# A change to a kernel

A Trainium2 kernel in Tile. Each change is traced through the code before it is run; then its result is given, and at the end why.

## The inputs

From the reference program:

~~~python
D_MODEL = 1024
BATCH = 1
SEQ = 512
DEPTH = 2
HEAD_DIM = 64
ATTN_WIDTH = D_MODEL // 2
CONV_WIDTH = D_MODEL - ATTN_WIDTH
N_ATTN_HEADS = ATTN_WIDTH // HEAD_DIM
N_CONV_GROUPS = CONV_WIDTH // HEAD_DIM
IN_PROJ_WIDTH = 3 * ATTN_WIDTH + 3 * CONV_WIDTH
CONV_K = 3
ROPE_DIM = HEAD_DIM // 4
ROPE_THETA = 500000.0
DILATED_BRANCHES = ((128, 1), (512, 4), (2048, 16))
FFN_HIDDEN = ((8 * D_MODEL // 3 + 255) // 256) * 256
RMS_EPS = 1e-6
NEG_INF = -1e30
kernel_name = "hybrid_dilated_attn_shortconv_encoder"
_drawn_inputs = setup_inputs
def setup_inputs(seed: int = 0) -> dict:
    key = jax.random.key(seed)
    ks = jax.random.split(key, 16)
    f32 = jnp.float32
    def gain(k, shape):
        return 1.0 + 0.02 * jax.random.normal(k, shape, f32)
    x = jax.random.normal(ks[0], (BATCH, SEQ, D_MODEL), f32)
    offsets = jax.random.randint(ks[1], (BATCH, 1), 0, 1024, dtype=jnp.int32)
    positions = (jnp.arange(SEQ, dtype=jnp.int32)[None, :] + offsets).astype(jnp.int32)
    return {
        "x": x,
        "positions": positions,
        "pre_mix_norm": gain(ks[2], (DEPTH, D_MODEL)),
        "w_in": jax.random.normal(ks[3], (DEPTH, D_MODEL, IN_PROJ_WIDTH), f32) * D_MODEL ** -0.5,
        "conv_w": jax.random.normal(ks[4], (DEPTH, CONV_K, CONV_WIDTH), f32) * CONV_K ** -0.5,
        "attn_out_norm": gain(ks[5], (DEPTH, ATTN_WIDTH)),
        "conv_out_norm": gain(ks[6], (DEPTH, CONV_WIDTH)),
        "w_out": jax.random.normal(ks[7], (DEPTH, D_MODEL, D_MODEL), f32) * D_MODEL ** -0.5,
        "post_mix_norm": gain(ks[8], (DEPTH, D_MODEL)),
        "pre_ffn_norm": gain(ks[9], (DEPTH, D_MODEL)),
        "w_gate_up": jax.random.normal(ks[10], (DEPTH, D_MODEL, 2 * FFN_HIDDEN), f32) * D_MODEL ** -0.5,
        "w_down": jax.random.normal(ks[11], (DEPTH, FFN_HIDDEN, D_MODEL), f32) * FFN_HIDDEN ** -0.5,
        "post_ffn_norm": gain(ks[12], (DEPTH, D_MODEL)),
    }
def setup_inputs(seed=0):
    import zlib
    import numpy as np
    out = dict(_drawn_inputs(seed))
    spreads = {}
    factors = {'attn_out_norm': 3.064, 'conv_out_norm': 3.359, 'post_ffn_norm': 3.426}
    for name, (base, spread) in spreads.items():
        noise = np.random.default_rng([zlib.crc32(name.encode()), seed]).standard_normal(out[name].shape)
        drawn = base * np.exp(spread * noise) if base else spread * noise
        out[name] = __import__('jax').numpy.asarray(drawn.astype(out[name].dtype))
    for name, factor in factors.items():
        out[name] = (out[name] * factor).astype(out[name].dtype)
    return out
~~~

## The kernel

This version passes the check below.

~~~python
from contextlib import ExitStack
import numpy as np
import concourse.bass as bass
import concourse.tile as tile
from concourse import mybir
from concourse._compat import with_exitstack
from concourse.masks import make_identity
F32 = mybir.dt.float32
F32R = mybir.dt.float32r
I32 = mybir.dt.int32
AF = mybir.ActivationFunctionType
ALU = mybir.AluOpType
PSUM = bass.MemoryType.PSUM
P = 128
S = 512
D = 1024
DEPTH = 2
NT = S // P
KT = D // P
FFN = 2816
MT = FFN // P
NCHUNK = 49
EPS = 1e-6
MAGIC = 12582912.0
C_ATT, C_CNV, C_TAP, C_PRE, C_FRQ = 0, 4, 8, 20, 28
NCOL = 36
RAW_AHEAD, LOOK, WBUFS = 2, 2, 4
POOL_CHUNKS = (0, 1, 2, 3, 4, 5, 16, 17, 18, 48)
NDIRECT = 8
PACE = (1, 2)
LAG = 2
START, BG = 6, 2
TURN, TURN_GU, TURN_D, TURN_ROT = 4, 6, 3, 6
LOADS = "f0 w0 f1 w1 p0 f2 w2 f3 w3 f4 w4 f5 w5 f6 w6 f7 w7 x0 x1 x2 x3".split()
FIRST = ["f0 w0 f1 w1 r", "f2 w2", "f3 w3", "f4 w4", "f5 w5", "f6 w6 f7 w7 r", "n0 n1", "n2 n3 i"]
WARM = 12
def _pi_parts():
    two_pi = 2.0 * np.pi
    parts = []
    rest = two_pi
    for _ in range(2):
        m, e = np.frexp(rest)
        p = np.ldexp(np.floor(np.ldexp(m, 11)), int(e) - 11)
        parts.append(float(p))
        rest -= p
    parts.append(float(np.float32(rest)))
    return parts
@with_exitstack
def encoder(ctx: ExitStack, tc: tile.TileContext, x, xT, pos, mask, cols, rows, w, out):
    nc = tc.nc
    cpool = ctx.enter_context(tc.tile_pool(name="cpool", bufs=1))
    sb = ctx.enter_context(tc.tile_pool(name="sb", bufs=1))
    ps = ctx.enter_context(tc.tile_pool(name="ps", bufs=1, space=PSUM))
    uid = [0]
    def nm(base):
        uid[0] += 1
        return f"{base}_{uid[0]}"
    def big(shape, dt=F32):
        return sb.tile(shape, dt, tag="big", bufs=11, name=nm("big"))
    def tmp(shape, dt=F32):
        return sb.tile(shape, dt, tag="tmp", bufs=4, name=nm("tmp"))
    def row(shape, dt=F32):
        return sb.tile(shape, dt, tag="row", bufs=3, name=nm("row"))
    def mid(shape, dt=F32):
        return sb.tile(shape, dt, tag="mid", bufs=3, name=nm("mid"))
    def small(n, dt=F32):
        return sb.tile([P, n], dt, tag="small", bufs=24, name=nm("small"))
    def bank(tag):
        return ps.tile([P, 512], F32, tag=tag, bufs={"acc": 4, "att": 3, "pv": 1}[tag], name=nm(tag))
    raws = {}
    def load_raw(i, c=0, d=1024):
        if i not in raws:
            raws[i] = sb.tile([P, 1024], F32, tag="raw", bufs=RAW_AHEAD + 1, name=nm("raw"))
        nc.sync.dma_start(raws[i][:, c:d], w[i // 2][:, (i % 2) * 1024 + c:(i % 2) * 1024 + d])
    tc.keep_in_program_order(nc.scalar.preload_act_table_set("trig_and_small"))
    col_sb = cpool.tile([P, DEPTH, NCOL], F32, tag="cols", name="col_sb")
    nc.scalar.dma_start(col_sb, cols)
    x_sb = [cpool.tile([P, D], F32, tag=f"x{t}", name=f"x{t}") for t in range(NT)]
    x_f = [big([P, 4, S]) for _ in range(2)]
    pos_sb = cpool.tile([P, NT], I32, tag="pos", name="pos_sb")
    for o in LOADS:
        i = int(o[1])
        if o[0] == "x":
            nc.sync.dma_start(x_sb[i], x[i * P:(i + 1) * P, :])
        elif o[0] == "f":
            nc.sync.dma_start(x_f[i // 4][:, i % 4, :], xT[i])
        elif o[0] == "w":
            load_raw(i // 2, i % 2 * 512, i % 2 * 512 + 512)
        else:
            nc.sync.dma_start(pos_sb, pos)
    def load_row(l, i):
        g = sb.tile([P, D], F32, tag="gain", bufs=2, name=nm("gain"))
        nc.sync.dma_start(g, rows[l, i].partition_broadcast(P))
        return g
    ident = cpool.tile([P, P], F32, tag="ident", name="ident")
    make_identity(nc, ident)
    mask_sb = cpool.tile([P, 896], F32, tag="mask", name="mask_sb")
    eps_sb = cpool.tile([P, 1], F32, tag="eps", name="eps_sb")
    nc.gpsimd.memset(eps_sb, EPS)
    ones = cpool.tile([P, 2], F32, tag="ones", name="ones")
    nc.gpsimd.memset(ones, 1.0)
    blank = tmp([P, P])
    nc.vector.memset(blank, 0.0)
    def warm_up():
        b = bank("att")
        for _ in range(WARM):
            nc.tensor.matmul(b[:, :P], blank, blank, start=True, stop=True)
    halves = {}
    def new_half(i):
        hi = sb.tile([P, 1024], F32R, tag="wh", bufs=WBUFS, name=nm("wh"))
        lo = sb.tile([P, 1024], F32R, tag="wl", bufs=WBUFS, name=nm("wl"))
        halves[i] = (hi, lo)
        return hi, lo
    def split_half(i):
        if i >= 2 * DEPTH * NCHUNK or i in halves:
            return
        for k in range(i, min(i + RAW_AHEAD, 2 * DEPTH * NCHUNK - 1) + 1):
            if k not in raws:
                load_raw(k)
        hi, lo = new_half(i)
        on_pool = (i // 2) % NCHUNK in POOL_CHUNKS
        nc.scalar.copy(hi, raws[i])
        (nc.gpsimd if on_pool else nc.vector).tensor_sub(lo, raws[i], hi.bitcast(F32))
    def take(n, h, keep=None):
        i = 2 * n + h
        keep = i if keep is None else keep
        for k in range(i, min(i + LOOK, keep + WBUFS - 1) + 1):
            split_half(k)
        return halves[i]
    def mm3(o, sh, sl, mh, ml, start, stop):
        nc.tensor.matmul(o, sh, mh, start=start, stop=False)
        nc.tensor.matmul(o, sh, ml, start=False, stop=False)
        nc.tensor.matmul(o, sl, mh, start=False, stop=stop)
    def mean_part(s, n):
        u = small(1)
        v = small(1)
        nc.vector.tensor_scalar(u, s, 1.0 / n, EPS, op0=ALU.mult, op1=ALU.add)
        nc.vector.tensor_scalar(v, u, -0.5, None, op0=ALU.mult)
        return u, v
    def rsqrt_mean(s, n, k=1, part=None):
        v = small(k)
        y = small(k)
        t = small(k)
        u0, v0 = (eps_sb, -0.5 * EPS) if part is None else part
        nc.scalar.activation(y, s, AF.Ln, scale=1.0 / n, bias=u0)
        nc.vector.tensor_scalar(v, s, -0.5 / n, v0, op0=ALU.mult, op1=ALU.add)
        nc.scalar.activation(y, y, AF.Exp, scale=-0.5)
        r = small(k)
        if k == 1:
            nc.vector.scalar_tensor_tensor(t, y, v, y, op0=ALU.mult, op1=ALU.mult)
        else:
            nc.vector.tensor_mul(t, y, y)
            nc.vector.tensor_mul(t, t, v)
        nc.vector.scalar_tensor_tensor(r, t, 1.5, y, op0=ALU.add, op1=ALU.mult)
        return r
    def log_table():
        tc.keep_in_program_order(nc.scalar.preload_act_table_set("natural_log_exp_and_others"))
    def new_hT():
        return [[big([P, 4, S], F32R) for _ in range(2)] for _ in range(2)]
    def normed(t, gain):
        h = mid([P, D])
        ss = small(1)
        nc.scalar.activation(h, x_sb[t], AF.Square, accum_out=ss)
        r = rsqrt_mean(ss, D)
        nc.vector.scalar_tensor_tensor(h, x_sb[t], r, gain, op0=ALU.mult, op1=ALU.mult)
        return h
    def transposed(t, h, hT, tag):
        for g in range(2):
            b = bank(tag)
            for k in range(4):
                nc.tensor.transpose(b[:, k * P:(k + 1) * P], h[:, (4 * g + k) * P:(4 * g + k + 1) * P], ident)
            b4 = b.rearrange("p (k t) -> p k t", k=4)
            hi = hT[0][g][:, :, t * P:(t + 1) * P]
            lo = hT[1][g][:, :, t * P:(t + 1) * P]
            nc.scalar.copy(hi, b4)
            nc.vector.tensor_sub(lo, b4, hi.bitcast(F32))
    def pair_part(n, accs, hT, c0, c1, step=None, keep=None):
        for kt in range(KT):
            hi, lo = take(n, kt // 4, keep)
            for m in range(2):
                b = (kt % 4) * 256 + m * P
                mm3(accs[m][:, c0:c1], hi[:, b:b + P], lo[:, b:b + P], hT[0][kt // 4][:, kt % 4, c0:c1],
                    hT[1][kt // 4][:, kt % 4, c0:c1], kt == 0, kt == KT - 1)
            if step is not None:
                step()
    def pair_full(n, hT, step=None):
        accs = [bank("acc"), bank("acc")]
        pair_part(n, accs, hT, 0, S, step)
        return accs
    angles = []
    def rotary_values():
        posf = small(NT)
        nc.gpsimd.tensor_copy(posf, pos_sb)
        ang = cpool.tile([P, NT, 8], F32, tag="ang", name="ang")
        for t in range(NT):
            nc.gpsimd.tensor_scalar(ang[:, t, :], col_sb[:, 0, C_FRQ:C_FRQ + 8], posf[:, t:t + 1], None, op0=ALU.mult)
        a = ang.rearrange("p t f -> p (t f)")
        k = small(32)
        kc = small(32)
        m = small(32)
        nc.gpsimd.tensor_scalar(k, a, float(1.0 / (2 * np.pi)), MAGIC, op0=ALU.mult, op1=ALU.add)
        nc.gpsimd.tensor_scalar(k, k, -MAGIC, None, op0=ALU.add)
        nc.gpsimd.tensor_scalar(kc, k, 1.0 / 2048.0, MAGIC, op0=ALU.mult, op1=ALU.add)
        nc.gpsimd.tensor_scalar(kc, kc, -MAGIC, 2048.0, op0=ALU.add, op1=ALU.mult)
        nc.gpsimd.tensor_sub(k, k, kc)
        parts = _pi_parts()
        for c in parts:
            for kk in (kc, k):
                nc.gpsimd.tensor_scalar(m, kk, -c, None, op0=ALU.mult)
                nc.gpsimd.tensor_add(a, a, m)
        nc.gpsimd.tensor_scalar(k, a, float(1.0 / (2 * np.pi)), MAGIC, op0=ALU.mult, op1=ALU.add)
        nc.gpsimd.tensor_scalar(k, k, -MAGIC, None, op0=ALU.add)
        for c in parts:
            nc.gpsimd.tensor_scalar(m, k, -c, None, op0=ALU.mult)
            nc.gpsimd.tensor_add(a, a, m)
        yield
        lim = 3.1415925
        nc.gpsimd.tensor_scalar(a, a, lim, -lim, op0=ALU.min, op1=ALU.max)
        sn = cpool.tile([P, NT, 8], F32, tag="sn", name="sn")
        cs = cpool.tile([P, NT, 8], F32, tag="cs", name="cs")
        nc.scalar.activation(sn, ang, AF.Sin)
        nc.vector.scalar_tensor_tensor(a, a, -1.0, a, op0=ALU.mult, op1=ALU.max)
        nc.gpsimd.tensor_scalar(a, a, -1.0, float(np.pi / 2), op0=ALU.mult, op1=ALU.add)
        nc.scalar.activation(cs, ang, AF.Sin)
        log_table()
        angles.extend((cs, sn))
        yield
    def rotary_tables(cs, sn, inv):
        tabs = []
        for which in range(3):
            nat = mid([P, NT, P])
            nc.gpsimd.memset(nat, float(which != 1))
            if which == 2:
                for t in range(NT):
                    nc.vector.tensor_scalar(nat[:, t, :], nat[:, t, :], inv[:, 2 * t:2 * t + 1], None, op0=ALU.mult)
            src = sn if which else cs
            for hd in range(2 if which < 2 else 0):
                lo8 = nat[:, :, hd * 64:hd * 64 + 8]
                hi8 = nat[:, :, hd * 64 + 8:hd * 64 + 16]
                if which:
                    nc.vector.tensor_scalar(lo8, src, -1.0, None, op0=ALU.mult)
                else:
                    nc.vector.tensor_copy(lo8, src)
                nc.vector.tensor_copy(hi8, src)
            b = bank("att")
            for t in range(NT):
                nc.tensor.transpose(b[:, t * P:(t + 1) * P], nat[:, t, :], ident)
            if which < 2:
                tab = cpool.tile([P, S], F32, tag=f"rot{which}", name=f"rot{which}")
            else:
                inv2 = sb.tile([P, D], F32, tag="gain", bufs=2, name=nm("gain"))[:, :S]
                tab = inv2
            nc.scalar.copy(tab, b)
            tabs.append(tab)
        both = sb.tile([P, D], F32, tag="gain", bufs=2, name=nm("gain"))
        scaled = [both[:, :S], both[:, S:]]
        for k in range(2):
            nc.vector.tensor_mul(scaled[k], tabs[k], inv2)
        nc.vector.tensor_mul(inv2, inv2, inv2)
        return tabs[:2], scaled, inv2
    SWAP = [(i + 8) % 16 if i < 16 else i for i in range(32)]
    def rope_split(accs, tabs, qk, kl):
        half = [slice(0, 64), slice(64, 128)]
        for i in range(2):
            rot = tmp([P, S])
            swp = tmp([P, S])
            nc.vector.tensor_mul(rot, accs[i], tabs[0])
            yield
            nc.vector.stream_shuffle(swp, accs[i], SWAP)
            yield
            nc.vector.tensor_mul(swp, swp, tabs[1])
            yield
            nc.vector.tensor_add(rot, rot, swp)
            yield
            for hd in range(2):
                own, other = half[hd], half[1 - hd]
                hi = qk[own, 2 * i + hd, :]
                nc.scalar.copy(hi, rot[own])
                if i == 1:
                    nc.scalar.copy(qk[other, 2 + hd, :], rot[own])
                lo = kl[own] if i == 1 else qk[other, hd, :]
                nc.vector.tensor_sub(lo, rot[own], hi.bitcast(F32))
                yield
    def finish_merged(src, idx, gcol, merged, kt, sq):
        hi = merged[kt // 2][:, kt % 2, 0, :]
        lo = merged[kt // 2][:, kt % 2, 1, :]
        nc.scalar.activation(hi, src, AF.Copy, scale=gcol)
        nc.vector.scalar_tensor_tensor(lo, src, gcol, hi.bitcast(F32), op0=ALU.mult, op1=ALU.subtract)
        if idx == 0:
            nc.scalar.activation(sq, src, AF.Square)
        else:
            t = tmp([P, S])
            nc.scalar.activation(t, src, AF.Square)
            nc.gpsimd.tensor_add(sq, sq, t)
    background = []
    def run_background(n=None):
        while background and n != 0:
            try:
                next(background[0])
                n = None if n is None else n - 1
            except StopIteration:
                background.pop(0)
    def attention(l, qks, V, merged, sq):
        state = {"tail": None}
        def scores(pair, qt, hd):
            r = slice(hd * 64, hd * 64 + 64)
            qk, kl = qks[pair]
            q0 = qt * P
            sc = bank("att")
            nc.tensor.matmul(sc, qk[:, hd, q0:q0 + P], qk[:, 2 + hd, :], start=True, stop=False)
            nc.tensor.matmul(sc, qk[r, hd, q0:q0 + P], kl[r, :], start=False, stop=True)
            sm = row([P, S])
            least = small(1)
            off = 384 - P * qt
            nc.vector.tensor_tensor_reduce(sm, sc, mask_sb[:, off:off + S], -0.125, 3e38,
                                           op0=ALU.add, op1=ALU.min, accum_out=least)
            den = small(1)
            nc.scalar.activation(sm, sm, AF.Exp, bias=least, scale=-1.0, accum_out=den)
            rden = small(1)
            nc.vector.reciprocal(rden, den)
            nc.vector.tensor_scalar(sm, sm, rden, None, op0=ALU.mult)
            return sm
        def turned(sm, dst):
            tp = bank("att")
            for k in range(NT):
                nc.tensor.transpose(tp[:, k * P:(k + 1) * P], sm[:, k * P:(k + 1) * P], ident)
            nc.scalar.copy(dst, tp.rearrange("p (k q) -> p k q", k=NT))
        def weighted(pair, half, PT, o):
            for k in range(NT):
                for hd in range(2):
                    hc = (2 * pair + hd) * 64
                    nc.tensor.matmul(o[hd * 64:hd * 64 + 64, half * 256:half * 256 + 256],
                                     V[:, k, hc:hc + 64], PT[hd][:, k, :], start=k == 0, stop=k == NT - 1)
            if half == 1:
                finish_merged(o, pair, col_sb[:, l, C_ATT + pair:C_ATT + pair + 1], merged, pair, sq)
        waiting = []
        o = None
        for pair in range(4):
            for half in range(2):
                PT = None
                for qi in range(2):
                    for hd in range(2):
                        sm = scores(pair, 2 * half + qi, hd)
                        yield
                        if len(waiting) >= LAG:
                            waiting.pop(0)()
                            yield
                        if PT is None:
                            PT = [mid([P, NT, 2 * P]) for _ in range(2)]
                            if half == 0:
                                o = bank("pv")
                        def stage(sm=sm, dst=PT[hd][:, :, qi * P:(qi + 1) * P], last=qi == 1 and hd == 1,
                                  a=(pair, half, PT, o)):
                            turned(sm, dst)
                            if last:
                                state["tail"] = a
                        waiting.append(stage)
                        if state["tail"] is not None and not (qi == 0 and hd == 0):
                            weighted(*state["tail"])
                            state["tail"] = None
                            yield
        while waiting:
            waiting.pop(0)()
            yield
        weighted(*state["tail"])
    def conv_tile(i, u, b, c, merged, l, sq):
        tap = col_sb[:, l, C_TAP + 3 * i:C_TAP + 3 * i + 3]
        z = tmp([P, S])
        nc.vector.tensor_mul(z, c, u)
        yield
        y = tmp([P, S])
        nc.vector.tensor_scalar(y, z, tap[:, 1:2], None, op0=ALU.mult)
        yield
        nc.vector.scalar_tensor_tensor(y[:, 1:], z[:, :S - 1], tap[:, 0:1], y[:, 1:], op0=ALU.mult, op1=ALU.add)
        yield
        nc.vector.scalar_tensor_tensor(y[:, :S - 1], z[:, 1:], tap[:, 2:3], y[:, :S - 1], op0=ALU.mult, op1=ALU.add)
        yield
        nc.vector.tensor_mul(y, y, b)
        yield
        finish_merged(y, i, col_sb[:, l, C_CNV + i:C_CNV + i + 1], merged, 4 + i, sq)
    def row_scales(sq, tag, inv=None):
        b = bank(tag)
        for t in range(NT):
            nc.tensor.matmul(b[:, 2 * t:2 * t + 2], sq[:, t * P:(t + 1) * P], ones, start=True, stop=True)
        s = small(8)
        nc.vector.tensor_copy(s, b[:, 0:8])
        if inv is None:
            return rsqrt_mean(s, 512, 8)
        for _ in range(2):
            nc.vector.tensor_mul(s, s, inv)
        r = rsqrt_mean(s, 512, 8)
        nc.vector.tensor_mul(r, r, inv)
        return r
    def first_values(hT, V):
        inv = cpool.tile([P, 2 * NT], F32, tag="inv", name="inv")
        accs = [bank("acc") for _ in range(NT)]
        rotary = rotary_values()
        ss = small(NT)
        with tc.manual_schedule(engines={mybir.EngineType.Activation, mybir.EngineType.DVE}):
            for kt in range(KT):
                for o in FIRST[kt].split():
                    if o == "r":
                        next(rotary)
                        continue
                    if o == "i":
                        r = rsqrt_mean(ss, D, NT)
                        for k in range(2):
                            nc.vector.tensor_copy(inv[:, k::2], r)
                        continue
                    i = int(o[1])
                    if o[0] == "f":
                        src = x_f[i // 4][:, i % 4, :]
                        g = col_sb[:, 0, C_PRE + i:C_PRE + i + 1]
                        hi = hT[0][i // 4][:, i % 4, :]
                        nc.scalar.activation(hi, src, AF.Copy, scale=g)
                        nc.vector.scalar_tensor_tensor(hT[1][i // 4][:, i % 4, :], src, g, hi.bitcast(F32),
                                                       op0=ALU.mult, op1=ALU.subtract)
                    elif o[0] == "w":
                        hi, lo = halves[i // 2] if i // 2 in halves else new_half(i // 2)
                        c = slice(i % 2 * 512, i % 2 * 512 + 512)
                        nc.scalar.copy(hi[:, c], raws[i // 2][:, c])
                        nc.vector.tensor_sub(lo[:, c], raws[i // 2][:, c], hi[:, c].bitcast(F32))
                    else:
                        nc.scalar.activation(mid([P, D]), x_sb[i], AF.Square, accum_out=ss[:, i:i + 1])
                hi, lo = halves[kt // 2]
                c = (kt % 2) * 512
                for t in range(NT):
                    mm3(accs[t], hT[0][kt // 4][:, kt % 4, t * P:(t + 1) * P],
                        hT[1][kt // 4][:, kt % 4, t * P:(t + 1) * P], hi[:, c:c + 512], lo[:, c:c + 512],
                        kt == 0, kt == KT - 1)
            for t in range(NT):
                nc.scalar.activation(V[:, t, :], accs[t], AF.Copy, scale=inv[:, 2 * t:2 * t + 1])
        return inv
    def in_proj_attention(l, hT, h, tables):
        base = l * NCHUNK
        V = big([P, NT, S])
        accs = [None] * NT
        def values(t, g, turn=None):
            if accs[t] is None:
                accs[t] = bank("acc")
            for kt in range(4 * g, 4 * g + 4):
                if turn is not None and kt == 4 + TURN // 2:
                    transposed(turn, h[turn], hT, "acc")
                hi, lo = take(base + g, (kt % 4) // 2, 2 * base if t < NT - 1 else None)
                c = (kt % 2) * 512
                mm3(accs[t], hT[0][g][:, kt % 4, t * P:(t + 1) * P], hT[1][g][:, kt % 4, t * P:(t + 1) * P],
                    hi[:, c:c + 512], lo[:, c:c + 512], kt == 0, kt == KT - 1)
            if g == 1:
                nc.scalar.copy(V[:, t, :], accs[t])
        inv = None
        if l == 0:
            inv = first_values(hT, V)
            nc.sync.dma_start(mask_sb, mask)
        else:
            for o in [(0, 0), (0, 1, 2), (1, 0), (1, 1, 3), (2, 0), (2, 1), (3, 0), (3, 1)]:
                values(*o)
        qks = [None] * 4
        merged = [None] * 4
        sq_a = sb.tile([P, S], F32, tag="sqa", bufs=1, name=nm("sqa"))
        sq_c = sb.tile([P, S], F32, tag="sqc", bufs=1, name=nm("sqc"))
        att = attention(l, qks, V, merged, sq_a)
        count = [0]
        def advance():
            for _ in range(PACE[count[0] % len(PACE)]):
                next(att, None)
            run_background(BG)
            count[0] += 1
        made = []
        for j in range(4):
            if j == 1:
                merged[0:2] = [big([P, 2, 2, S], F32R) for _ in range(2)]
            seen = [0]
            def step():
                seen[0] += 1
                if l == 0 and j == 0 and seen[0] == TURN_ROT:
                    made.extend(rotary_tables(*angles, inv))
                if j > 1 or (j == 1 and seen[0] > START):
                    advance()
                elif j == 1:
                    run_background(BG)
            accs = pair_full(base + 2 + j, hT, step)
            if l == 0 and j == 0:
                tables, scaled, inv2 = made
            qk = big([P, 4, S], F32R)
            kl = sb.tile([P, S], F32R, tag="kl", bufs=3, name=nm("kl"))
            background.append(rope_split(accs, scaled if l == 0 else tables, qk, kl))
            qks[j] = (qk, kl)
        merged[2:4] = [big([P, 2, 2, S], F32R) for _ in range(2)]
        kinds = ["u", "c", "b"] * 4
        held = {}
        for n in range(6):
            accs = pair_full(base + 6 + n, hT, advance)
            for m in range(2):
                i, kind = divmod(2 * n + m, 3)
                kind = "ucb"[kind]
                if kind == "u":
                    t = sb.tile([P, S], F32, tag="u", bufs=2, name=nm("u"))
                    if l == 0:
                        nc.vector.tensor_mul(t, accs[m], inv2)
                    else:
                        nc.scalar.copy(t, accs[m])
                    held["u", i] = t
                else:
                    held[kind, i] = accs[m]
                if kind == "b":
                    background.append(conv_tile(i, held["u", i], held["b", i], held["c", i], merged, l, sq_c))
        for _ in att:
            pass
        run_background()
        return merged, sq_a, sq_c, tables, inv
    def residual(t, parts, r):
        for f in range(2):
            xs = x_sb[t][:, f * 512:f * 512 + 512]
            nc.vector.scalar_tensor_tensor(xs, parts[f][t], r, xs, op0=ALU.mult, op1=ALU.add)
    def out_proj(l, merged, sq_a, sq_c, inv):
        base = l * NCHUNK + 12
        gpost = load_row(l, 1)
        mix = [[None] * NT for _ in range(2)]
        ssq = [small(2) for _ in range(NT)]
        part0 = [None] * NT
        hT = None
        hs = [None] * NT
        def part(t, f, which, tag, turn=None):
            acc = bank(tag)
            for k in range(4):
                if turn is not None and k == TURN // 2:
                    transposed(turn, hs[turn], hT, "acc")
                kt = 4 * which + k
                hi, lo = take(base + 2 * f + which, k // 2, 2 * (base + 2 * f + (which if f == 0 else 0)) if t < NT - 1 else None)
                c = (k % 2) * 512
                st = merged[kt // 2]
                mm3(acc, st[:, kt % 2, 0, t * P:(t + 1) * P], st[:, kt % 2, 1, t * P:(t + 1) * P],
                    hi[:, c:c + 512], lo[:, c:c + 512], k == 0, k == 3)
            return acc
        a = [part(0, 0, 0, "acc"), part(1, 0, 0, "acc")]
        rs_a = row_scales(sq_a, "att")
        a += [part(t, 0, 0, "acc") for t in (2, 3)]
        rs_c = row_scales(sq_c, "att", inv)
        def evac(t, f, a, c):
            m = mix[f][t] = (row if f else tmp)([P, S])
            nc.scalar.activation(m, a, AF.Copy, scale=rs_a[:, 2 * t:2 * t + 1])
            nc.vector.scalar_tensor_tensor(m, c, rs_c[:, 2 * t:2 * t + 1], m, op0=ALU.mult, op1=ALU.add)
            j = row([P, S])
            nc.scalar.activation(j, m, AF.Square, accum_out=ssq[t][:, f:f + 1])
            nc.gpsimd.tensor_mul(m, m, gpost[:, f * 512:f * 512 + 512])
        for t in range(NT):
            evac(t, 0, a[t], part(t, 0, 1, "att"))
            part0[t] = mean_part(ssq[t][:, 0:1], D)
        hT = new_hT()
        gffn = load_row(l, 2)
        for t in range(NT):
            a = part(t, 1, 0, "att")
            c = part(t, 1, 1, "att", t - 2 if t >= 2 else None)
            evac(t, 1, a, c)
            r = rsqrt_mean(ssq[t][:, 1:2], D, part=part0[t])
            residual(t, mix, r)
            hs[t] = normed(t, gffn)
        return hT, hs
    def feed_forward(l, hT, hs):
        base = l * NCHUNK + 16
        gpost = load_row(l, 3)
        gnext = load_row(l + 1, 0) if l + 1 < DEPTH else None
        acth = [None] * (MT // 2)
        stage = {}
        def act_dst(m):
            if acth[m // 2] is None:
                acth[m // 2] = big([P, 2, 2, S], F32R)
            return acth[m // 2][:, m % 2, 0, :], acth[m // 2][:, m % 2, 1, :]
        def split(m, src):
            hi, lo = act_dst(m)
            nc.scalar.copy(hi, src)
            nc.vector.tensor_sub(lo, src, hi.bitcast(F32))
        def gated(m, accs):
            sg = tmp([P, S])
            nc.scalar.activation(sg, accs[0], AF.Silu)
            if m < NDIRECT:
                nc.vector.tensor_mul(sg, accs[1], sg)
                split(m, sg)
            else:
                q, i = divmod(m - NDIRECT, 4)
                if i == 0:
                    stage[q] = big([P, 4, S]) if m + 4 <= MT else mid([P, 2, S])
                nc.vector.tensor_mul(stage[q][:, i, :], accs[1], sg)
        def turning(t):
            n = [0]
            def step():
                n[0] += 1
                if n[0] == TURN_GU:
                    transposed(t, hs[t], hT, "att")
            return step
        g0 = [bank("acc"), bank("acc")]
        g1 = [bank("acc"), bank("acc")]
        pair_part(base, g0, hT, 0, 256, turning(2), 2 * base)
        pair_part(base + 1, g1, hT, 0, 256, turning(3), 2 * base)
        pair_part(base, g0, hT, 256, 512)
        gated(0, g0)
        pair_part(base + 1, g1, hT, 256, 512)
        gated(1, g1)
        for m in range(2, MT):
            gated(m, pair_full(base + m, hT))
        dbase = l * NCHUNK + 38
        fx = [[None] * NT for _ in range(2)]
        ssq = [small(2) for _ in range(NT)]
        part0 = [None] * NT
        hT = None
        hs = [None] * NT
        done = set()
        def down(f, m, t, acc, keep=None):
            if m >= NDIRECT and m not in done:
                q, i = divmod(m - NDIRECT, 4)
                split(m, stage[q][:, i, :])
            done.add(m)
            u = f * MT + m
            wh, wl = take(dbase + u // 4, (u % 4) // 2, keep)
            c = (u % 2) * 512
            hi, lo = act_dst(m)
            mm3(acc, hi[:, t * P:(t + 1) * P], lo[:, t * P:(t + 1) * P], wh[:, c:c + 512], wl[:, c:c + 512],
                m == 0, m == MT - 1)
        def evac(f, t, acc):
            j = row([P, S])
            nc.scalar.activation(j, acc, AF.Square, accum_out=ssq[t][:, f:f + 1])
            fx[f][t] = (row if f else tmp)([P, S])
            nc.vector.tensor_mul(fx[f][t], acc, gpost[:, f * 512:f * 512 + 512])
        log_table()
        for f in range(2):
            accs = [bank("acc") for _ in range(NT)] if f == 0 else [bank(g) for g in ("att", "att", "att", "pv")]
            tail = 4 if f == 0 else 8
            for m in range(MT - tail):
                if f == 0:
                    for k in range(m, min(m + 4, MT)):
                        if k >= NDIRECT and k not in done:
                            q, i = divmod(k - NDIRECT, 4)
                            split(k, stage[q][:, i, :])
                            done.add(k)
                for t in range(NT):
                    down(f, m, t, accs[t])
            if f == 1 and gnext is not None:
                hT = new_hT()
            for t in range(NT):
                for m in range(MT - tail, MT):
                    if m == MT - tail + TURN_D and f == 1 and gnext is not None and t >= 2:
                        transposed(t - 2, hs[t - 2], hT, "acc")
                        hs[t - 2] = None
                    down(f, m, t, accs[t], 2 * dbase + (f * MT + MT - tail) // 2 if t < NT - 1 else None)
                evac(f, t, accs[t])
                if f == 0:
                    part0[t] = mean_part(ssq[t][:, 0:1], D)
                else:
                    r = rsqrt_mean(ssq[t][:, 1:2], D, part=part0[t])
                    residual(t, fx, r)
                    if gnext is not None:
                        hs[t] = normed(t, gnext)
                    else:
                        nc.sync.dma_start(out[t * P:(t + 1) * P, :512], x_sb[t][:, :512])
                        nc.scalar.dma_start(out[t * P:(t + 1) * P, 512:], x_sb[t][:, 512:])
        return hT, hs
    with tc.manual_schedule(engines={mybir.EngineType.PE, mybir.EngineType.SP}):
        warm_up()
        hs = [None] * NT
        hT = new_hT()
        tables = None
        for l in range(DEPTH):
            merged, sq_a, sq_c, tables, inv = in_proj_attention(l, hT, hs, tables)
            hT, hs = out_proj(l, merged, sq_a, sq_c, inv)
            hT, hs = feed_forward(l, hT, hs)
def _weight_chunks(w_in, w_out, w_gate_up, w_down):
    out = np.empty((DEPTH * NCHUNK, P, 2048), np.float32)
    n = 0
    for l in range(DEPTH):
        wi = w_in[l].reshape(KT, P, 3072)
        def two(a, b):
            c = np.stack([wi[:, :, a:a + P], wi[:, :, b:b + P]], axis=2)
            return c.transpose(1, 0, 2, 3).reshape(P, 2048)
        chunks = []
        for c in range(2):
            chunks.append(wi[4 * c:4 * c + 4, :, 1024:1536].transpose(1, 0, 2).reshape(P, 2048))
        for j in range(4):
            chunks.append(two(j * P, 512 + j * P))
        order = []
        for i in range(4):
            order += [1536 + i * P, 2560 + i * P, 2048 + i * P]
        for k in range(6):
            chunks.append(two(order[2 * k], order[2 * k + 1]))
        wo = w_out[l].reshape(2, 4, P, 2, 512)
        for f in range(2):
            for c in range(2):
                chunks.append(wo[c, :, :, f, :].transpose(1, 0, 2).reshape(P, 2048))
        wg = w_gate_up[l].reshape(KT, P, 2, MT, P)
        for m in range(MT):
            chunks.append(wg[:, :, :, m, :].transpose(1, 0, 2, 3).reshape(P, 2048))
        wd = w_down[l].reshape(MT, P, 2, 512).transpose(2, 0, 1, 3).reshape(2 * MT, P, 512)
        for c in range(11):
            chunks.append(wd[4 * c:4 * c + 4].transpose(1, 0, 2).reshape(P, 2048))
        for c in chunks:
            out[n] = c
            n += 1
    return out
def _columns(attn_out_norm, conv_out_norm, conv_w, pre_mix_norm):
    out = np.empty((P, DEPTH, NCOL), np.float32)
    for l in range(DEPTH):
        out[:, l, C_ATT:C_ATT + 4] = attn_out_norm[l].reshape(4, P).T
        out[:, l, C_CNV:C_CNV + 4] = conv_out_norm[l].reshape(4, P).T
        out[:, l, C_TAP:C_TAP + 12] = conv_w[l].reshape(3, 4, P).transpose(2, 1, 0).reshape(P, 12)
        out[:, l, C_FRQ:] = np.power(np.float32(500000.0), -np.arange(0, 16, 2, dtype=np.float32) / np.float32(16))
        out[:, l, C_PRE:C_PRE + KT] = pre_mix_norm[l].reshape(KT, P).T
    return out
def _mask_table():
    d = np.arange(896)[None, :] - 384 - np.arange(P)[:, None]
    a = np.abs(d)
    c = (a <= 64).astype(int) + ((a <= 256) & (d % 4 == 0)) + (d % 16 == 0)
    t = np.full(d.shape, -1e30)
    t[c > 0] = 8.0 * np.log(c[c > 0])
    return t.astype(np.float32)
def kernel(**inputs):
    import concourse.bacc as _bacc
    from concourse.bass_utils import run_bass_kernel_spmd as _run
    a = {k: np.ascontiguousarray(np.asarray(v)) for k, v in inputs.items()}
    arrays = {
        "in_x": a["x"].reshape(S, D),
        "in_xT": np.ascontiguousarray(a["x"].reshape(S, D).T).reshape(KT, P, S),
        "in_pos": np.ascontiguousarray(a["positions"].reshape(NT, P).T),
        "in_mask": _mask_table(),
        "in_cols": _columns(a["attn_out_norm"], a["conv_out_norm"], a["conv_w"], a["pre_mix_norm"]),
        "in_rows": np.stack([a["pre_mix_norm"], a["post_mix_norm"], a["pre_ffn_norm"], a["post_ffn_norm"]], axis=1),
        "in_w": _weight_chunks(a["w_in"], a["w_out"], a["w_gate_up"], a["w_down"]),
    }
    nc = _bacc.Bacc("TRN2", target_bir_lowering=False, num_devices=1)
    args = [nc.dram_tensor(k, v.shape, mybir.dt.from_np(v.dtype), kind="ExternalInput").ap() for k, v in arrays.items()]
    args.append(nc.dram_tensor("out_0_dram", (S, D), F32, kind="ExternalOutput").ap())
    with tile.TileContext(nc) as tc:
        encoder(tc, *args)
    r = _run(nc, [arrays], core_ids=[0])
    return r.results[0]["out_0_dram"].reshape(1, S, D)
~~~

## The check

Each version is built for the chip and then run in the instruction-level simulator with its race detector on. The run must end, and the outputs must be finite and agree with the reference within bounds. A version can fail by a data race, a semaphore race, a deadlock, NaN or inf, wrong values, a read of memory that it has not written, or a refusal by the build. The simulator fills memory that was never written with NaN and refuses most reads of bytes that still belong to an earlier tile. Tile gives a tile its slot at its first write; tiles of one tag take their slots in the order in which the code first writes them, while other ready work may be reordered; a deadlock over slots is found when the kernel is built.

## Change 1, to the kernel above

~~~diff
--- before.py
+++ after.py
@@ -278,8 +278,10 @@
                 nc.scalar.copy(hi, rot[own])
                 if i == 1:
                     nc.scalar.copy(qk[other, 2 + hd, :], rot[own])
-                lo = kl[own] if i == 1 else qk[other, hd, :]
+                lo = kl[own, hd, :] if i == 1 else qk[other, hd, :]
                 nc.vector.tensor_sub(lo, rot[own], hi.bitcast(F32))
+                if i == 1:
+                    nc.scalar.copy(kl[other, hd, :], lo.bitcast(F32))
                 yield
     def finish_merged(src, idx, gcol, merged, kt, sq):
         hi = merged[kt // 2][:, kt % 2, 0, :]
@@ -303,12 +305,11 @@
     def attention(l, qks, V, merged, sq):
         state = {"tail": None}
         def scores(pair, qt, hd):
-            r = slice(hd * 64, hd * 64 + 64)
             qk, kl = qks[pair]
             q0 = qt * P
             sc = bank("att")
             nc.tensor.matmul(sc, qk[:, hd, q0:q0 + P], qk[:, 2 + hd, :], start=True, stop=False)
-            nc.tensor.matmul(sc, qk[r, hd, q0:q0 + P], kl[r, :], start=False, stop=True)
+            nc.tensor.matmul(sc, qk[:, hd, q0:q0 + P], kl[:, hd, :], start=False, stop=True)
             sm = row([P, S])
             least = small(1)
             off = 384 - P * qt
@@ -482,7 +483,7 @@
             if l == 0 and j == 0:
                 tables, scaled, inv2 = made
             qk = big([P, 4, S], F32R)
-            kl = sb.tile([P, S], F32R, tag="kl", bufs=3, name=nm("kl"))
+            kl = sb.tile([P, 2, S], F32R, tag="kl", bufs=3, name=nm("kl"))
             background.append(rope_split(accs, scaled if l == 0 else tables, qk, kl))
             qks[j] = (qk, kl)
         merged[2:4] = [big([P, 2, 2, S], F32R) for _ in range(2)]
~~~

### Trace

1. The hunks in order.
 - `rope_split`: for `i == 1`, `lo` becomes `kl[own, hd, :]` instead of `kl[own]`. A new `nc.scalar.copy(kl[other, hd, :], lo.bitcast(F32))` follows the subtraction.
 - `scores`: `r` is dropped. The second matmul reads `qk[:, hd, q0:q0 + P]` and `kl[:, hd, :]`, contracting 128 rows instead of 64, into the same `att` bank.
 - `in_proj_attention`: the tile of tag `kl` (pool `sb`, bufs=3) goes from `[P, S]` to `[P, 2, S]`.

2. Are all bytes of the new `kl` written before the matmul reads them? For hd=0, own is 0:64 and other is 64:128: the subtraction writes `kl[0:64, 0]` and the copy writes `kl[64:128, 0]`. For hd=1, `kl[64:128, 1]` and `kl[0:64, 1]` are written. All four quarters get data. Both writes come before the `yield` of that trip.

3. Could attention of pair j be traced before its `rope_split` is finished? One generator yields 2 × (4 + 2) = 12 times. `pair_full` calls `step` 8 times. For pair 0, projection j=1 runs `run_background(BG)` 8 times with n=2, which is 16 resumptions, and attention starts only at `seen[0] > START`, the seventh step. By then 6 × 2 = 12 resumptions have passed the twelfth yield, which stands after the last copy. The new copy adds no yield, so the pacing is unchanged. The later pairs have the same generator length. This closes.

4. Is the product right? In `qk`, slot hd holds the high half of q on `own` and, from `lo = qk[other, hd, :]` at i=0, the low half of q on `other`. Slot 2+hd holds the high half of k on both. The first matmul gives q_hi·k_hi + q_lo·k_hi. The old second one gave q_hi·k_lo. The new one adds q_lo·k_lo, the missing small term, because `kl[other, hd]` repeats k_lo. The value is at least as accurate.

5. Are the operands legal? `lo` is `kl[own, hd, :]`, [64, 512] F32R, with contiguous columns. The copy is ScalarE, SBUF to SBUF, from partitions 0:64 to 64:128 or back, the same geometry as `nc.scalar.copy(qk[other, 2 + hd, :], rot[own])`. Its output is typed F32R, so the matmul reads rounded data. Its source depends on the VectorE subtraction, an edge that Tile adds. The matmul output is 512 fp32, one bank. `start=True` on the first matmul covers the same 128 output partitions, and `stop=True` remains on the second.

6. Does the larger tile fit? Tag `kl` goes from 3 × 2048 = 6144 to 3 × 4096 = 12288 bytes per partition. The rest of `sb`, per partition:
 - big 11 × 8192 = 90112
 - tmp 4 × 2048 = 8192
 - row 3 × 2048 = 6144
 - mid 3 × 4096 = 12288
 - small 24 × 128 = 3072 (widest is 32 floats)
 - raw 3 × 4096 = 12288
 - gain 2 × 4096 = 8192
 - wh and wl 2 × 4 × 4096 = 32768
 - sqa and sqc 4096
 - u 2 × 2048 = 4096

 Running total: 90112, 98304, 104448, 116736, 119808, 132096, 140288, 173056, 177152, 181248. With the old `kl` this is 187392; with the new, 193536.

7. `cpool`: x0..x3 16384, rot0 and rot1 4096, mask 3584, ident 512, cols 2 × 36 × 4 = 288, ang, sn and cs 3 × 128 = 384, inv 32, and pos, eps and ones at most 32 each when padded, 96. The sum is 25376.

8. Totals: before, 187392 + 25376 = 212768. After, 193536 + 25376 = 218912. The Trainium skill's SBUF page gives 224 KiB active on trn2 less 16 KiB of DMA-descriptor scratch, about 208 KiB, or 212992 bytes. The passing version is 224 bytes below that. The changed version is 5920 bytes above it. Rounding of small tiles cannot recover this: all of `small` and the tiny constants together are under 5 KiB, and they are counted at their real widest size.

9. Could lifetimes let tags overlap? `cpool` and `sb` are both entered on `ctx` and stay open for the whole kernel, and every tag has its own slots sized to its widest tile. Nothing in the diff shrinks another tag or a `bufs`. PSUM is untouched: acc 4 + att 3 + pv 1 = 8 banks.

10. Slot order: `kl` keeps three slots, allocated once per pair, and its last reader is still the second matmul of `scores`. No new wait cycle appears in that order.

11. Arithmetic, write coverage and operand rules all close. The one fault is 6144 extra bytes in a partition with about 224 free. It does not depend on the schedule and is met when the pools are placed, before any instruction runs. The forecast is a build refusal for lack of SBUF space.

Verdict before the run: the build refuses it (chance of passing: 4 in 100).

### Result

The version was refused by the build.

~~~text
ValueError: Not enough space for pool "sb" with 189 kb per partition, max_allocated=0 in MemoryType.SB. There was 183.0625 kb per partition left
  Pool allocated at kernel.py:52
  line 732, in kernel: encoder(tc, *args)
~~~

## Trying a fix

Step 8 found this fault. The message's 189 kb for pool "sb" is that step's 193536 bytes; the 183.0625 kb left is 187456, so 6080 bytes must go. Tag `kl`, widened to `[P, 2, S]`, set it off; two `kl` slots and one `u` slot give 187392.

~~~diff
--- before.py
+++ after.py
@@ -484,5 +484,5 @@
                 tables, scaled, inv2 = made
             qk = big([P, 4, S], F32R)
-            kl = sb.tile([P, 2, S], F32R, tag="kl", bufs=3, name=nm("kl"))
+            kl = sb.tile([P, 2, S], F32R, tag="kl", bufs=2, name=nm("kl"))
             background.append(rope_split(accs, scaled if l == 0 else tables, qk, kl))
             qks[j] = (qk, kl)
@@ -496,5 +496,5 @@
                 kind = "ucb"[kind]
                 if kind == "u":
-                    t = sb.tile([P, S], F32, tag="u", bufs=2, name=nm("u"))
+                    t = sb.tile([P, S], F32, tag="u", bufs=1, name=nm("u"))
                     if l == 0:
                         nc.vector.tensor_mul(t, accs[m], inv2)
~~~

The pool fits with 64 bytes spare. Pair 0's last scores are traced at attention resumption 14 of the 15 made by the end of j=2, before pair 2 writes `kl`; pair 1's, at 32, precede pair 3's write after 36. With one `u` slot, the second and fourth `u` writes wait for a `tensor_mul(z, c, u)` traced later, which needs nothing from them. The remaining risk is a slot deadlock there. Chance of passing: 85 in 100.

The patched version passed the check.

The run confirms that the pool now fits and that neither two `kl` slots nor one `u` slot makes a deadlock or a race for the check; the version was not run on a chip. The patch cures the fault and keeps the added term. It gives up one buffered `kl` pair and the overlap of the second and fourth `u` writes with the tile before. Neither hunk was run alone.

## Why change 1 failed

A pool must fit in what the pools placed before it have left, and each tag counts `bufs` slots of its widest tile. The first half of the rule comes from the message, the second from the language's description of pools. Before the change, the one-row `kl` kept `sb` at 187392 bytes, just under what was left.

By the same count neither hunk suffices alone: two `kl` slots with two `u` slots give 189440 bytes, and three `kl` slots with one `u` slot give 191488.

On a chip. The build refuses this version, so no program exists and nothing reaches a chip.

The trace in hindsight. The forecast was right, and steps 6 and 8 decided it.

Step 8's "224 bytes below that" is false: 187456 less 187392 is 64. Its "5920 bytes above it" should be 6080. Step 11 repeats "about 224 free". All three come from a total 160 bytes short outside `sb`, if the limit is 212992.

Step 3's "which is 16 resumptions" is false: the generator has 12 yields, ends on the thirteenth `next`, and the list is then empty. The conclusion about the first six steps stands.

The refusal settles space only; write coverage and arithmetic of the doubled `kl` are supported by the pass of the patched version.

To carry over. When a change makes the widest tile of a tag wider, multiply the growth by `bufs` and compare it with the free bytes of the partition. Here 6144 bytes were added where 64 were free.
